# A change to a kernel

A Trainium2 kernel in raw Bass. Each change is traced through the code before it is run; then its result is given, and at the end why.

## The inputs

From the reference program:

~~~python
D_MODEL = 1024
BATCH = 1
SEQ = 512
DEPTH = 2
DEC_BATCH = 8
DEC_SEQ = 8
PAST_LEN = 4096
PAGE_SIZE = 128
D_PLE = 256
D_FF = 2816
D_HALF = D_MODEL // 2
H_A = 4
DK_A = D_HALF // H_A
DV_A = D_HALF // H_A
H_B = 4
DK_B = D_HALF // 2 // H_B
DV_B = D_HALF // H_B
GLA_RANK = 16
GLA_GATE_NORM = 16.0
H_C = 4
DK_C = D_MODEL // H_C
DV_C = 2 * D_MODEL // H_C
ROPE_THETA = 10000.0
CHUNK = 64
EPS = 1e-6
N_AB_LAYERS = (DEPTH + 1) // 2
N_RET_LAYERS = DEPTH // 2
AB_SIZES = (H_A * DK_A, H_A * DK_A, H_A * DV_A, H_A * DV_A,
            H_B * DK_B, H_B * DK_B, H_B * DV_B, GLA_RANK, H_B * DV_B)
RET_SIZES = (H_C * DK_C, H_C * DK_C, H_C * DV_C, H_C * DV_C)
kernel_name = "hgrn2_gla_retnet_macaron_step"
F32 = jnp.float32
_drawn_inputs = setup_inputs
def setup_inputs(seed: int = 0) -> dict:
    key = jax.random.key(seed)
    ks = iter(jax.random.split(key, 40))
    def nrm(shape, scale):
        return jax.random.normal(next(ks), shape, F32) * scale
    def gain(shape):
        return 1.0 + nrm(shape, 0.02)
    d_ab_in = sum(AB_SIZES)
    d_ret_in = sum(RET_SIZES)
    return {
        "x_prompt": nrm((BATCH, SEQ, D_MODEL), 1.0),
        "x_sample": nrm((DEC_BATCH, DEC_SEQ, D_MODEL), 1.0),
        "state_hgrn": nrm((N_AB_LAYERS, DEC_BATCH, H_A, DK_A, DV_A), 0.5),
        "state_gla": nrm((N_AB_LAYERS, DEC_BATCH, H_B, DK_B, DV_B), 0.5),
        "state_ret": nrm((N_RET_LAYERS, DEC_BATCH, H_C, DK_C, DV_C), 0.5),
        "p_prompt": nrm((DEPTH, BATCH, SEQ, D_PLE), 1.0),
        "p_sample": nrm((DEPTH, DEC_BATCH, DEC_SEQ, D_PLE), 1.0),
        "norm_ffn1": gain((DEPTH, D_MODEL)),
        "ffn1_w_in": nrm((DEPTH, D_MODEL, 2 * D_FF), D_MODEL ** -0.5),
        "ffn1_w_out": nrm((DEPTH, D_FF, D_MODEL), D_FF ** -0.5),
        "norm_mix": gain((DEPTH, D_MODEL)),
        "ab_w_in": nrm((N_AB_LAYERS, D_MODEL, d_ab_in), D_MODEL ** -0.5),
        "ab_w_gk2": nrm((N_AB_LAYERS, GLA_RANK, H_B * DK_B), GLA_RANK ** -0.5),
        "ab_b_gk": nrm((N_AB_LAYERS, H_B * DK_B), 0.1),
        "hgrn_lb_logits": nrm((N_AB_LAYERS + 1, H_A * DK_A), 0.5),
        "ab_gn_hgrn": gain((N_AB_LAYERS, DV_A)),
        "ab_gn_gla": gain((N_AB_LAYERS, DV_B)),
        "ab_w_out": nrm((N_AB_LAYERS, H_A * DV_A + H_B * DV_B, D_MODEL), D_MODEL ** -0.5),
        "ret_w_in": nrm((N_RET_LAYERS, D_MODEL, d_ret_in), D_MODEL ** -0.5),
        "ret_gn": gain((N_RET_LAYERS, DV_C)),
        "ret_w_out": nrm((N_RET_LAYERS, H_C * DV_C, D_MODEL), (H_C * DV_C) ** -0.5),
        "norm_ffn2": gain((DEPTH, D_MODEL)),
        "ffn2_w_in": nrm((DEPTH, D_MODEL, 2 * D_FF), D_MODEL ** -0.5),
        "ffn2_w_out": nrm((DEPTH, D_FF, D_MODEL), D_FF ** -0.5),
        "norm_ple": gain((DEPTH, D_MODEL)),
        "ple_w_gate": nrm((DEPTH, D_MODEL, D_MODEL), D_MODEL ** -0.5),
        "ple_w_proj": nrm((DEPTH, D_PLE, D_MODEL), D_PLE ** -0.5),
        "norm_final": gain((D_MODEL,)),
    }
def setup_inputs(seed=0):
    import zlib
    import numpy as np
    out = dict(_drawn_inputs(seed))
    spreads = {}
    factors = {'norm_ffn1': 3.616,
     'ab_gn_hgrn': 20.274,
     'ab_gn_gla': 20.114,
     'ret_gn': 61.032,
     'norm_ffn2': 5.853,
     'norm_ple': 64.0,
     'norm_final': 9.657}
    for name, (base, spread) in spreads.items():
        noise = np.random.default_rng([zlib.crc32(name.encode()), seed]).standard_normal(out[name].shape)
        drawn = base * np.exp(spread * noise) if base else spread * noise
        out[name] = __import__('jax').numpy.asarray(drawn.astype(out[name].dtype))
    for name, factor in factors.items():
        out[name] = (out[name] * factor).astype(out[name].dtype)
    return out
~~~

## The kernel

This version passes the check below. Parts that the changes do not touch are left out, as marked.

~~~python
import numpy as np
import concourse.bass as bass
import concourse.mybir as mybir
F32 = mybir.dt.float32
F32R = mybir.dt.float32r
I32 = mybir.dt.int32
ALU = mybir.AluOpType
ACT = mybir.ActivationFunctionType
P = 128
D = 1024
NB = D // P
TP, TS = 512, 64
T = TP + TS
# ... lines 14 to 47 left out
FROM_ONE = ("taken0", "taken1", "o_done", "oss", "orms", "ot", "omixl", "kl", "turned_out", "gated", "silu",
            "hid_low", "rkv", "rmix", "rnew", "ratt", "rturned_out")
def count(name, n):
    n = n if isinstance(n, Lin) else Lin(n)
    assert n.lowest() >= 0 and (not n.k or n.lowest() > 0 or name in FROM_ONE), name
    return (n + 1 if name in FROM_ONE else n).value()
def two(ap):
    return ap.rearrange("p (a b) -> p a b", a=2)
def build(nc, d, out):
    at = [16512]
# ... lines 58 to 94 left out
    at[0] = free
# ... lines 96 to 101 left out
    at[0] = free
# ... lines 103 to 129 left out
    at[0] = free
# ... lines 131 to 158 left out
    ps = nc.alloc_psum_tensor("ps", [P, 8, 512], F32)
    sems = {}
    def S(name):
        if name not in sems:
            sems[name] = nc.alloc_semaphore(name)
        return sems[name]
# ... lines 165 to 167 left out
    block = block_cm.__enter__()
# ... lines 169 to 183 left out
    def per_group(name, ns):
        return {"sig": 4 if ns == 1 else 2, "scores": 8 * ns, "picked": 8 * ns, "qu": 8, "kl": 7, "u_up": 7,
                "l_up": 8, "turned": 2 * ns + 4, "turned_out": 2 * ns + 4, "s_step": 3, "S0_in": 16, "S_out": 32,
# ... lines 187 to 199 left out
    def group_count(name, ns, i, pair, k):
# ... lines 201 to 203 left out
        return Lin(H * per_group(name, 1) + pair * per_group(name, 2) + k)
    @block.sync
# ... lines 206 to 230 left out
    @block.tensor
    def _(pe):
        def product(bank_pair, w0, rhs, K, first_piece_col=0):
            last = None
            for k in range(K):
                w = slice((w0 + k) * P, (w0 + k + 1) * P)
# ... lines 237 to 243 left out
        def unit(n, u, rhs, K, w0=0, before=None, between=None, ks=None):
            pe.wait_ge(S("lo_made"), count("lo_made", n + 1))
            s = u.mod(2)
            pe.wait_ge(S(f"taken{s}"), count(f"taken{s}", u.div(2)))
            slot = n.mod(2)
            if before is None and between is None:
                product(s, w0, rhs, K, slot).then_inc(S("unit"), 1)
                return
            for k in ks or range(K):
                if before is not None:
                    before(k)
                w = slice((w0 + k) * P, (w0 + k + 1) * P)
                for j, (wt, r) in enumerate(((wh, 0), (wh, 1), (wl, 0))):
                    for a in range(2):
                        last = nc.tensor.matmul(
                            ps[:, 2 * s + a, 0:TH], lhsT=wt[:, slot, w],
                            rhs=rhs(r, k)[:, a * TH:(a + 1) * TH],
                            start=(k == 0 and j == 0), stop=(k == K - 1 and j == 2))
                if k == K - 1:
                    last.then_inc(S("unit"), 1)
                if between is not None and k % 2 == 1:
                    between(k // 2)
        def xin(r, k):
            return (xh, xl)[r][:, k, :]
        def hin(r, k):
# ... lines 269 to 274 left out
            last.then_inc(S("norm_sum"), 1)
        def gated_group(ns, n, u, i, pair, previous_norm, following=True):
            G = lambda name, k: group_count(name, ns, i, pair, k)
            rows = [slice(0, P)] if ns == 1 else [slice(0, 64), slice(64, P)]
            def scores(lev):
                if lev == 0:
                    ready_k(pe, ns, u, i)
                    ready_q(pe, ns, u, i)
                    ka, qa = gk[:, :], gq[:, :]
                else:
                    pe.wait_ge(S("qu"), count("qu", G("qu", lev)))
                    ka, qa = gk[:, :], qu[:, lev % 2, :]
# ... lines 287 to 292 stand in the diff
                    if j >= 2:
                        pe.wait_ge(S("picked"), count("picked", G("picked", j - 1)))
                    else:
                        pe.wait_ge(S("orms"), count("orms", G("orms", 0)))
                    for c in range(CH):
# ... lines 298 to 310 stand in the diff
                reached = early(pe, count("turned_out", G("turned_out", turn[0])))
                pe.wait_ge(S("ones"), 1)
                pe.wait_ge(S("turned_out"), reached)
                turn[0] += 1
            def turn_tiles(src, prompt):
                free_turn()
                if prompt:
                    for c in range(CH):
                        last = nc.tensor.transpose(ps[:, 7, c * P:(c + 1) * P], src[:, c * P:(c + 1) * P], ident[:, :])
                else:
                    last = nc.tensor.transpose(ps[0:TS, 7, 0:P], src[:, TP:T], ident[:, :])
                last.then_inc(S("turned"), 1)
# ... lines 323 to 330 left out
            def state_prompt():
                free_turn()
                for s in range(ns):
                    for c in range(CH):
                        last = nc.tensor.matmul(ps[rows[s], 7, c * P:(c + 1) * P], lhsT=klt[:, c, rows[s]],
                                                rhs=vt[:, s, c, :], start=True, stop=True)
                last.then_inc(S("turned"), 1)
            def state_sample():
                free_turn()
                pe.wait_ge(S("picked"), count("picked", G("picked", 8 * ns)))
                for s in range(ns):
                    pe.wait_ge(S("vm"), count("vm", G("vm", s + 1)))
                    for a in range(2):
                        last = nc.tensor.matmul(ps[rows[s], 6 + a, :], lhsT=klt[0:TS, CH, rows[s]],
                                                rhs=vm[0:TS, s, 4 * a:4 * a + 4, :], start=True, stop=True)
                last.then_inc(S("turned"), 1)
            def outputs(s):
# ... lines 348 to 352 left out
                for c in range(CH):
                    t = slice(c * P, (c + 1) * P)
                    last = nc.tensor.matmul(ps[:, 4, t], lhsT=vt[:, s, c, :], rhs=att[:, s, t],
                                            start=True, stop=(c == 0))
                    if c:
                        last = nc.tensor.matmul(ps[:, 4, t], lhsT=St[rows[s], c - 1, :], rhs=qu[rows[s], 0, t],
# ... lines 359 to 361 left out
                if s:
                    last.then_inc(S("own_tokens"), 1)
                    pe.wait_ge(S("own_tokens"), count("own_tokens", pair + 1))
                for b in range(NBAT):
                    t = slice(LS * b, LS * b + LS)
                    last = nc.tensor.matmul(ps[:, 5, t], lhsT=S0[rows[s], b, :],
                                            rhs=qu[rows[s], 0, TP + LS * b:TP + LS * b + LS],
# ... lines 369 to 371 left out
            if ns == 1:
                between = {
# ... lines 374 to 380 left out
            else:
                between = {
# ... lines 383 to 388 left out
                    (5, 0): [state_prompt], (5, 1): [state_sample, lambda: outputs(0)],
                    (5, 2): [lambda: head_norm(ns, i, pair, 0)], (5, 3): [lambda: outputs(1)],
                }
            def put_in(k):
                def run(q):
                    for step in between.get((k, q), ()):
                        step()
                return run
            for k in range(2 * ns + (2 if following else 0)):
                unit(n + k, u + k, xin, NB, between=put_in(k))
            if not following:
                for k in range(2 * ns, 2 * ns + 2):
# ... lines 401 to 408 stand in the diff
            pe.wait_ge(S("osq"), count("osq", group_count("osq", ns, i, pair, s + 1)))
            for a in range(2):
                last = nc.tensor.matmul(ps[:, 4 + a, 0:TH], lhsT=ones[:, :],
                                        rhs=hsq[max(s, 0)][:, a * TH:(a + 1) * TH], start=True, stop=True)
            last.then_inc(S("oss"), 1)
        def retention_head(n, u, i, before_last=False, last_head=False):
            R = lambda k, per: Lin(k, per, i)
            def turn_k(kk):
                pe.wait_ge(S("rturned_out"), count("rturned_out", R(kk, 6)))
                if kk == 0:
                    pe.wait_ge(S("rot_k0"), count("rot_k0", R(1, 1)))
                    pe.wait_ge(S("rot_k1"), count("rot_k1", R(1, 1)))
# ... lines 421 to 485 left out
            def mean():
# ... lines 487 to 492 left out
            def variance():
# ... lines 494 to 499 left out
            between = {
                (0, 2): [lambda: turn_k(0)], (0, 3): [lambda: scores(0)], (1, 0): [lambda: turn_k(1)],
                (1, 1): [lambda: scores(1)], (1, 3): [lambda: turn_v(0)],
                (2, 0): [lambda: scores(2)], (2, 2): [lambda: turn_v(1)],
                (3, 0): [lambda: scores(3)], (3, 2): [lambda: turn_v(2)],
                (4, 0): [lambda: outputs(0)], (4, 1): [lambda: turn_v(3)], (4, 2): [lambda: outputs(1)],
                (4, 3): [lambda: scores(4)],
                (5, 0): [own_tokens, lambda: sequence(0, 0)], (5, 1): [lambda: sequence(0, 1), lambda: outputs(2)],
                (5, 2): [lambda: sequence(1, 0)], (5, 3): [lambda: sequence(1, 1), lambda: outputs(3)],
                (6, 0): [lambda: sequence(2, 0), lambda: prompt_state(0)], (6, 1): [lambda: sequence(2, 1)],
                (6, 2): [lambda: sequence(3, 0), lambda: prompt_state(1)], (6, 3): [lambda: sequence(3, 1)],
                (7, 0): [lambda: sequence(4, 0), lambda: sequence(4, 1)],
# ... lines 512 to 518 stand in the diff
                    for step in between.get((k, q), ()):
                        step()
                return run
# ... lines 522 to 528 stand in the diff
        def projection(n, u, ready=None, between={}):
            for m in range(NB):
                wait = lambda k: pe.wait_ge(S("rmixl"), count("rmixl", ready(k)))
                if m == 0 and ready is None:
                    pe.wait_ge(S("rmixl"), count("rmixl", 4 * (H - 1)))
                unit(n + m // 2, u + m, hin, 4, w0=4 * (m % 2), before=wait if m == 0 and ready else None)
                if m in between:
                    between[m]()
        def first_unit(norm, n, u, quarter=2):
            def between(q):
                if q == quarter:
                    norm_sum(norm)
            unit(n, u, xin, NB, before=lambda k: pe.wait_ge(S("xl_made"), count("xl_made", NB * norm + k + 1)),
                 between=between)
        pe.wait_ge(S("ones"), count("ones", 1))
        for ph_ in phases:
            n, u, norm = Lin(ph_["n"]), Lin(ph_["u"]), ph_["norm"]
            if ph_["kind"] == "ffn":
                j0 = ph_["j"]
                first_unit(norm, n, u, quarter=3 if norm in (0, 4) else 2)
                for k in range(1, 4):
                    unit(n + k, u + k, xin, NB)
                for part, J in enumerate(FF_PARTS):
                    with pe.Fori(0 if part else 1, J // 2) as i:
                        for k in range(4):
                            unit(Lin(n.c + k, 4, i), Lin(u.c + k, 4, i), xin, NB)
                    n, u = n + 2 * J, u + 2 * J
                    for m in range(NB):
                        unit(n + m, u + m, hin, J,
                             before=(lambda k: pe.wait_ge(S("hid_low"), count("hid_low", j0 + k + 1))) if m == 0 else None)
                    n, u, j0 = n + NB, u + NB, j0 + J
            elif ph_["kind"] == "ab":
                pe.wait_ge(S("ident_in"), count("ident_in", 16))
                first_unit(norm, n, u)
                unit(n + 1, u + 1, xin, NB)
# ... lines 564 to 570 left out
                unit(n + 2, u + 2, xin, NB)
# ... lines 572 to 582 left out
                for m in range(2, NB):
                    unit(n + m, u + m, hin, NB)
            elif ph_["kind"] == "ret":
                first_unit(norm, n, u)
                for k in range(1, 4):
                    unit(n + k, u + k, xin, NB)
# ... lines 589 to 592 left out
            else:
                first_unit(norm, n, u)
                for m in range(1, NB):
                    unit(n + m, u + m, xin, NB)
                pe.wait_ge(S("p_low"), count("p_low", 2 * (ph_["layer"] + 1)))
                n, u = n + NB, u + NB
                for m in range(NB):
                    unit(n + m // 4, u + m, lambda r, k: (ph, pl)[r][:, k, :], 2, w0=2 * (m % 4))
        norm_sum(8)
    @block.scalar
    def _(act):
        def split(n, used):
            if n.c >= N_PIECES:
                return
            r = n.mod(NRAW)
            act.wait_ge(S(f"landed{r}"), count(f"landed{r}", Lin(16 * (n.c // NRAW + 1), 16 * n.k // NRAW, n.i)))
            act.wait_ge(S("unit"), count("unit", used))
            nc.scalar.activation(wh[:, n.mod(2), :], raw[:, r, :], ACT.Copy).then_inc(S("hi_made"), 1)
# ... lines 611 to 626 left out
        def gated_group(ns, n, u, i, pair, previous, following):
            G = lambda name, k: group_count(name, ns, i, pair, k)
            rounds = [0]
            def turn_out(dst, prompt):
                rounds[0] += 1
                act.wait_ge(S("turned"), count("turned", G("turned", rounds[0])))
                if prompt:
                    src = ps[:, 7, :].rearrange("p (c k) -> p c k", c=CH)
                    nc.scalar.activation(dst[:, 0:CH, :], src, ACT.Copy).then_inc(S("turned_out"), 1)
                else:
                    nc.scalar.activation(dst[0:TS, CH, :], ps[0:TS, 7, 0:P], ACT.Copy).then_inc(S("turned_out"), 1)
# ... lines 638 to 665 left out
            elif ns == 1:
                heads_high(*previous)
            step(1)
            if ns == 2:
                turn_out(vt[:, 1], True)
                turn_out(vt[:, 1], False)
                heads_high(*previous)
# ... lines 673 to 687 left out
            if ns == 2:
                head_root(ns, i, pair, 0)
# ... lines 690 to 703 left out
            nc.scalar.activation(s2[:, :], s1[:, :], ACT.Exp, scale=-1.0).then_inc(S("gk_ln"), 1)
            act.wait_ge(S("gk_ln"), count("gk_ln", 3 * p + 2))
            nc.scalar.activation(s1[:, :], s2[:, :], ACT.Ln, bias=1.0).then_inc(S("gk_ln"), 1)
        def decay_exp(p):
            act.wait_ge(S("gk_min"), count("gk_min", p + 1))
            nc.scalar.activation(decay[:, p, :], gkz[p], ACT.Exp, scale=1.0 / 16).then_inc(S("decay"), 1)
        def key_sigmoids():
            nc.scalar.activation(s1[:, :], kz[:, :], ACT.Sigmoid).then_inc(S("sig"), 1)
            nc.scalar.activation(s2[:, :], kz[:, :], ACT.Sigmoid, scale=-1.0).then_inc(S("sig"), 1)
        def query_sigmoid():
            nc.scalar.activation(gq[:, :], qz[:, :], ACT.Sigmoid).then_inc(S("sig"), 1)
        def head_root(ns, i, pair, s):
            G = lambda name, k: group_count(name, ns, i, pair, k)
# ... lines 717 to 725 stand in the diff
                nc.scalar.activation(dst, hout[r], ACT.Copy).then_inc(S("omixh"), 1)
        def retention_head(n, u, i, before_last=False, last_head=False):
            R = lambda k, per: Lin(k, per, i)
            o = 8 if last_head else 12
            def step(k):
                split(n + (k + 2), u + (k + 1 if k < o else o + 2 * (k - o + 1)))
            def turned_v(vb):
                act.wait_ge(S("rturned"), count("rturned", R(3 + vb, 6)))
                nc.scalar.activation(rvt[:, 0:CH, vb * P:(vb + 1) * P],
                                     ps[:, 7, :].rearrange("p (c k) -> p c k", c=CH), ACT.Copy)
                nc.scalar.activation(rvt[0:TS, CH, vb * P:(vb + 1) * P], ps[0:TS, 6, 0:P], ACT.Copy)\
                    .then_inc(S("rturned_out"), 1)
            def silu(gb):
# ... lines 739 to 806 left out
        for ph_ in phases:
            n, u, norm = Lin(ph_["n"]), Lin(ph_["u"]), ph_["norm"]
            norm_root(norm)
            def x_new(k):
                act.wait_ge(S(f"taken{(u + k).mod(2)}"), count(f"taken{(u + k).mod(2)}", (u + k).div(2) + 1))
            if ph_["kind"] == "ffn":
                j0 = ph_["j"]
                for part, J in enumerate(FF_PARTS):
                    with act.Fori(0, J // 2) as i:
                        for k in range(2):
                            nn, uu = Lin(n.c + 2 * k, 4, i), Lin(u.c + 2 * k, 4, i)
                            j = Lin(j0 + k, 2, i)
                            split(nn + 2, uu + 1)
# ... lines 820 to 829 stand in the diff
                        if part == 2:
                            norm_prep(norm + 1, m, lambda: x_new(m))
                    n, u = n + NB, u + NB
            elif ph_["kind"] == "ab":
                split(n + 2, u + 1)
                split(n + 3, u + 2)
                act.wait_ge(S(f"taken{(u + 1).mod(2)}"), count(f"taken{(u + 1).mod(2)}", (u + 1).div(2) + 1))
                key_sigmoids()
                split(n + 4, u + 3)
                act.wait_ge(S(f"taken{(u + 2).mod(2)}"), count(f"taken{(u + 2).mod(2)}", (u + 2).div(2) + 1))
                query_sigmoid()
                n, u = n + 3, u + 3
                gated_group(1, n, u, 0, None, None, "hgrn")
                with act.Fori(1, H - 1) as i:
                    gated_group(1, Lin(n.c, 4, i, 1), Lin(u.c, 4, i, 1), i, None,
                                (1, i, None, -1), "hgrn")
                gated_group(1, n + 4 * (H - 1), u + 4 * (H - 1), H - 1, None,
                            (1, H - 2, None, 0), "gla")
                n, u = n + 4 * H, u + 4 * H
# ... lines 849 to 856 stand in the diff
                    norm_prep(norm + 1, m, lambda: x_new(m))
            elif ph_["kind"] == "ret":
                for k in range(4):
                    split(n + (k + 2), u + (k + 1))
                with act.Fori(0, H - 2) as i:
                    retention_head(Lin(n.c + 4, N_RET, i), Lin(u.c + 4, 12 + NB, i), i)
                retention_head(n + (4 + (H - 2) * N_RET), u + (4 + (H - 2) * (12 + NB)), H - 2, before_last=True)
                n, u = n + (H - 1) * N_RET, u + (4 + (H - 1) * (12 + NB) - NB)
                retention_head(n, u, H - 1, last_head=True)
                u = u + (8 + 2 * NB)
                for m in range(NB):
                    if m % 2 == 1:
# ... lines 869 to 885 left out
    @block.vector
    def _(dve):
        def split(n):
            if n.c >= N_PIECES:
                return
            dve.wait_ge(S("hi_made"), count("hi_made", n + 1))
            nc.vector.tensor_tensor(wl[:, n.mod(2), :], raw[:, n.mod(NRAW), :], wh[:, n.mod(2), :], ALU.subtract)\
                .then_inc(S("lo_made"), 1)
# ... lines 894 to 896 left out
        def scaled(dst, u):
            dve.wait_ge(S("unit"), count("unit", u + 1))
            nc.vector.tensor_tensor(two(dst), pair_of(u), two(rinv[:, :]), ALU.mult).then_inc(S(f"taken{u.mod(2)}"), 1)
        def add_to_x(m, u, scale):
            dve.wait_ge(S("unit"), count("unit", u + 1))
# ... lines 902 to 913 left out
        def gated_group(ns, n, u, i, pair, previous, following):
            G = lambda name, k: group_count(name, ns, i, pair, k)
            U = gU[:, :] if ns == 1 else decay[:, pair, :]
            def picked(lev):
                for s in range(ns):
# ... lines 919 to 926 left out
                    if lev == 0:
# ... lines 928 to 930 left out
                        nc.vector.tensor_tensor(att[0:TS, s, TP:T], smp, ident[0:TS, 0:TS], ALU.mult)\
                            .then_inc(S("picked"), 1)
                        continue
                    dve.wait_ge(S("picked"), count("picked", G("picked", j)))
# ... lines 935 to 938 left out
                    last.then_inc(S("picked"), 1)
# ... lines 940 to 956 left out
            def invert(quarter):
                if previous:
                    root_inverse(*previous, quarter)
            def gate_scaled(s):
                scaled(gate[:, s, :], u + (ns + s))
            def gated(s):
                dve.wait_ge(S("sig"), count("sig", G("sig", 4 if ns == 1 else s + 1)))
                nc.vector.tensor_tensor(gate[:, s, :], gate[:, s, :], s1[:, :], ALU.mult).then_inc(S("gate"), 1)
# ... lines 965 to 967 left out
            picked(0)
            split(n + 2)
            scaled(vf[:, :], u)
            picked(1)
# ... lines 972 to 976 left out
            picked(2)
            invert(2)
            level(4)
            if ns == 2:
# ... lines 981 to 984 left out
                picked(3)
                level(5)
                heads_output(*previous)
                split(n + 4)
                gate_scaled(0)
                gated(0)
                picked(4)
# ... lines 992 to 994 left out
                picked(5)
                level(7)
                gated(1)
            else:
                picked(3)
                invert(3)
                level(5)
                if previous:
                    heads_output(*previous)
                else:
                    decay_min(1)
                picked(4)
# ... lines 1007 to 1009 left out
                picked(5)
                level(7)
                gated(0)
            picked(6)
# ... lines 1014 to 1016 left out
            picked(7)
# ... lines 1018 to 1026 left out
            for c in range(CH):
# ... lines 1028 to 1035 left out
                last.then_inc(S("turned_out" if c == CH - 1 else "s_step"), 1)
# ... lines 1037 to 1041 left out
            nc.vector.tensor_tensor(Sn[:, :, :].rearrange("p (a b) k -> p a (b k)", a=2),
                                    Sn[:, :, :].rearrange("p (a b) k -> p a (b k)", a=2), ps[:, 6:8, :], ALU.add)\
                .then_inc(S("turned_out"), 1)
            if following == "hgrn":
                keys_ready(i, 1)
            if following:
# ... lines 1048 to 1051 left out
                else:
                    dve.wait_ge(S("unit"), count("unit", u + (2 * ns + 2)))
# ... lines 1054 to 1059 left out
                                           op0=ALU.min, op1=ALU.subtract).then_inc(S("gk_min"), 1)
        def keys_ready(i, ahead):
            h = i + ahead
            dve.wait_ge(S("sig"), count("sig", group_count("sig", 1, i, None, 4 * ahead + 2)))
            nc.vector.tensor_scalar(gU[:, :], s1[:, :], one_lb_at(h), lb_at(h), ALU.mult, ALU.add)
            nc.vector.tensor_scalar(gk[:, :], s2[:, :], one_lb_at(h), None, ALU.mult).then_inc(S("k_ready"), 1)
        def queries_ready(i, ahead):
            dve.wait_ge(S("sig"), count("sig", group_count("sig", 1, i, None, 4 * ahead + 3)))
            nc.vector.tensor_tensor(gq[:, :], gq[:, :], qz[:, :], ALU.mult).then_inc(S("q_ready"), 1)
        def root_inverse(ns, i, pair, s, quarter):
            r = quarter * ns // 4
            q = s - ns + 1 + r
            w = ns * T // 4
# ... lines 1073 to 1081 stand in the diff
                                               in1=hsq[r], op0=ALU.mult, op1=ALU.mult).then_inc(S("ot"), 1)
                dve.wait_ge(S("ot"), count("ot", G("ot", q + 1)))
                nc.vector.tensor_tensor(hout[r], hout[r], gate[:, r, :], ALU.mult).then_inc(S("omix"), 1)
        def one_lb_at(i):
            return bounds[:, 1, i, :]
        def lb_at(i):
            return bounds[:, 0, i, :]
        def queries_keys(n, u, R, norm_steps=None):
            tail = norm_steps or [lambda: None] * 3
            def rotate(dst, second, first, k):
                dve.wait_ge(S(f"taken{(u + k).mod(2)}"), count(f"taken{(u + k).mod(2)}", (u + k).div(2) + 1))
                nc.vector.tensor_tensor(dst[:, 0, :], rz[:, 0, :], cosT[:, :], ALU.mult)
                nc.vector.tensor_tensor(rtd[:, :], rz[:, 1, :], sinT[:, :], ALU.mult).then_inc(S("rot_a"), 1)
                dve.wait_ge(S("rot_a"), count("rot_a", R(first, 2)))
                nc.vector.tensor_tensor(dst[:, 0, :], dst[:, 0, :], rtd[:, :], ALU.subtract).then_inc(S(second), 1)
            tail[0]()
            split(n + 2)
            scaled(rz[:, 0, :], u)
# ... lines 1100 to 1107 stand in the diff
            scaled(rz[:, 0, :], u + 2)
            split(n + 5)
            scaled(rz[:, 1, :], u + 3)
            rotate(rk, "rot_k0", 2, 3)
        def retention_head(n, u, i, before_last=False, last_head=False):
            R = lambda k, per: Lin(k, per, i)
            def picked(j):
                dve.wait_ge(S("rscores"), count("rscores", R(j + 1, 5)))
                if j == 0:
                    dve.wait_ge(S("ctab_in"), count("ctab_in", R(16, 16)))
                if j < 4:
                    nc.vector.tensor_tensor(ratt[:, RAT[j]:RAT[j] + TP - P * j], ps[:, 4 + j % 2, 0:TP - P * j],
                                            Dm[:, 0:TP - P * j], ALU.mult).then_inc(S("ratt"), 1)
# ... lines 1121 to 1129 left out
            for k in range(4):
                split(n + (k + 2))
                picked(k)
# ... lines 1133 to 1135 left out
            for gb in range(4):
# ... lines 1137 to 1139 left out
                if gb == 0:
                    picked(4)
                if gb >= 2:
                    dve.wait_ge(S("rgate"), count("rgate", R(gb - 1, 4)))
                else:
                    dve.wait_ge(S("rturned"), count("rturned", R(5 + gb, 6)))
                scaled(rv[:, gb % 2, :], u + (4 + gb))
            def summed():
                dve.wait_ge(S("ro_out"), count("ro_out", R(5, 5)))
                nc.vector.tensor_tensor(rsum, ro[:, 0, :], ro[:, 1, :], ALU.add).then_inc(S("rsummed"), 1)
                for vb in (2, 3):
                    dve.wait_ge(S("rsummed"), count("rsummed", R(vb - 1, 3)))
                    nc.vector.tensor_tensor(rsum, rsum, ro[:, vb, :], ALU.add).then_inc(S("rsummed"), 1)
            def centred():
                dve.wait_ge(S("rmean"), count("rmean", R(1, 1)))
                for vb in range(4):
# ... lines 1156 to 1176 stand in the diff
                        split(n + (10 + m // 2))
# ... lines 1178 to 1190 stand in the diff
                if m % 2 == 1:
                    split(n + (14 + m // 2))
                add_to_x(m, u + (12 + m), 1.0)
        dve.wait_ge(S("small_in"), count("small_in", 32))
        nc.vector.memset(eps, EPS).then_inc(S("eps"), 1)
        nc.vector.tensor_tensor(lbmax, logits[:, 0:4], logits[:, 4:8], ALU.max).then_inc(S("lb"), 1)
        dve.wait_ge(S("lb"), count("lb", 1))
        nc.vector.tensor_tensor(lbe[:, 0:4], logits[:, 0:4], lbmax, ALU.subtract)
        nc.vector.tensor_tensor(lbe[:, 4:8], logits[:, 4:8], lbmax, ALU.subtract).then_inc(S("lb_shift"), 1)
        dve.wait_ge(S("lb_exp"), count("lb_exp", 1))
        nc.vector.tensor_tensor(lbs, lbe[:, 0:4], lbe[:, 4:8], ALU.add).then_inc(S("lb"), 1)
        dve.wait_ge(S("lb"), count("lb", 2))
        nc.vector.reciprocal(lbs, lbs).then_inc(S("lb"), 1)
# ... lines 1204 to 1217 left out
                dve.wait_ge(S("sqsum"), count("sqsum", m - 1))
                nc.vector.tensor_tensor(sqsum[:, :], sqsum[:, :], sq[:, m % 2, :], ALU.add)\
                    .then_inc(S("sqsum"), 1)
        for ph_ in phases:
            n, u, norm = Lin(ph_["n"]), Lin(ph_["u"]), ph_["norm"]
            norm_inverse(norm)
            if ph_["kind"] == "ffn":
                j0 = ph_["j"]
                for part, J in enumerate(FF_PARTS):
                    with dve.Fori(0, J // 2) as i:
                        for k in range(2):
                            nn, uu = Lin(n.c + 2 * k, 4, i), Lin(u.c + 2 * k, 4, i)
                            j = Lin(j0 + k, 2, i)
# ... lines 1231 to 1243 stand in the diff
                        add_to_x(m, u + m, 0.5)
                        if part == 2 and m:
                            norm_low(norm + 1, m - 1)
                    n, u = n + NB, u + NB
                norm_low(norm + 1, NB - 1)
            elif ph_["kind"] == "ab":
                dve.wait_ge(S("masks_in"), count("masks_in", 16))
                dve.wait_ge(S("ident_in"), count("ident_in", 16))
                split(n + 2)
                dve.wait_ge(S("unit"), count("unit", u + 1))
                nc.vector.tensor_tensor(two(lr[0:16, :]), ps[0:16, 2 * u.mod(2):2 * u.mod(2) + 2, 0:TH],
                                        two(rinv[0:16, :]), ALU.mult).then_inc(S(f"taken{u.mod(2)}"), 1)
                split(n + 3)
# ... lines 1257 to 1260 left out
                                            ALU.add).then_inc(S("gkz_out"), 1)
                keys_ready(0, 0)
                split(n + 4)
                scaled(qz[:, :], u + 2)
                queries_ready(0, 0)
                n, u = n + 3, u + 3
                gated_group(1, n, u, 0, None, None, "hgrn")
                with dve.Fori(1, H - 1) as i:
                    gated_group(1, Lin(n.c, 4, i, 1), Lin(u.c, 4, i, 1), i, None,
                                (1, i, None, -1), "hgrn")
                gated_group(1, n + 4 * (H - 1), u + 4 * (H - 1), H - 1, None,
                            (1, H - 2, None, 0), "gla")
                n, u = n + 4 * H, u + 4 * H
# ... lines 1274 to 1282 stand in the diff
                    add_to_x(m, u + m, 1.0)
                    if m:
                        norm_low(norm + 1, m - 1)
                norm_low(norm + 1, NB - 1)
            elif ph_["kind"] == "ret":
                dve.wait_ge(S("rope_in"), count("rope_in", 32))
                queries_keys(n, u, lambda k, per: Lin(k))
                with dve.Fori(0, H - 2) as i:
                    retention_head(Lin(n.c + 4, N_RET, i), Lin(u.c + 4, 12 + NB, i), i)
                retention_head(n + (4 + (H - 2) * N_RET), u + (4 + (H - 2) * (12 + NB)), H - 2, before_last=True)
                n, u = n + (H - 1) * N_RET, u + (4 + (H - 1) * (12 + NB) - NB)
                retention_head(n, u, H - 1, last_head=True)
# ... lines 1295 to 1301 left out
            else:
# ... lines 1303 to 1314 left out
                for m in range(NB):
                    if m % 4 == 3:
                        split(n + (m // 4 + 2))
                    dve.wait_ge(S("unit"), count("unit", u + (m + 1)))
# ... lines 1319 to 1332 left out
    @block.gpsimd
    def _(pool):
# ... lines 1335 to 1345 left out
        def gated_group(ns, u, i, pair, previous):
            G = lambda name, k: group_count(name, ns, i, pair, k)
            U = gU[:, :] if ns == 1 else decay[:, pair, :]
            reached = early(pool, count("turned_out", G("turned_out", 0)))
            pool.wait_ge(S("ones"), 1)
            pool.wait_ge(S("turned_out"), reached)
# ... lines 1352 to 1354 left out
            else:
                pool.dma_start(S0[:, :, :], d["s_gla"][pair]).then_inc(S("S0_in"), 16)
# ... lines 1357 to 1363 left out
            for lev in range(1, NLEV + 1):
# ... lines 1365 to 1367 left out
                if lev > 1:
                    if lev > 3:
                        pool.wait_ge(S("scores"), count("scores", G("scores", (lev - 1) * ns)))
                    elif lev == 2:
                        pool.wait_ge(S("turned_out"), count("turned_out", G("turned_out", 0)))
# ... lines 1373 to 1382 left out
                if lev == 4:
                    for s in range(ns):
                        pool.wait_ge(S("turned_out"), count("turned_out", G("turned_out", 2 * s + 2)))
# ... lines 1386 to 1392 left out
            reached = early(pool, count("turned_out", G("turned_out", 2 * ns + 3)))
            pool.wait_ge(S("ones"), 1)
            pool.wait_ge(S("turned_out"), reached)
            dst = out["hgrn_p"][i] if ns == 1 else out["gla_p"][pair]
            pool.dma_start(dst, St[:, CH - 1, :]).then_inc(S("S_out"), 16)
            reached = early(pool, count("turned_out", G("turned_out", 2 * ns + 4)))
            pool.wait_ge(S("ones"), 1)
            pool.wait_ge(S("turned_out"), reached)
            dst = out["hgrn_s"][i] if ns == 1 else out["gla_s"][pair]
            pool.dma_start(dst, Sn[:, :, :]).then_inc(S("S_out"), 16)
        def heads_low(ns, i, pair, s):
            G = lambda name, k: group_count(name, ns, i, pair, k)
            for r in range(ns):
# ... lines 1406 to 1409 left out
                else:
                    hi, lo = hid[0][:, 4 + 2 * pair + q, :], hid[1][:, 4 + 2 * pair + q, :]
# ... lines 1412 to 1422 left out
        def retention_head(u, i, before_last=False, last_head=False):
            R = lambda k, per: Lin(k, per, i)
# ... lines 1425 to 1466 left out
            if not last_head:
                rotate(u + 8, lambda k, per: R(k + per, per), rq, 1, 1, "rot_q1")
# ... lines 1469 to 1472 left out
            if not last_head:
                rotate(u + 8, lambda k, per: R(k + per, per), rk, 3, 2, "rot_k1")
            pool.wait_ge(S("rSt_stored"), count("rSt_stored", R(16, 16)))
        nc.gpsimd.memset(ones[:, :], 1.0).then_inc(S("ones"), 1)
        for ph_ in phases:
# ... lines 1478 to 1500 left out
            elif ph_["kind"] == "ret":
# ... lines 1502 to 1509 left out
                rotate(u0, lambda k, per: Lin(k), rq, 1, 1, "rot_q1")
                rotate(u0, lambda k, per: Lin(k), rk, 3, 2, "rot_k1")
# ... lines 1512 to 1525 left out
def _weight_stream(a):
# ... lines 1527 to 1544 left out
    for layer in range(2):
# ... lines 1546 to 1558 left out
        else:
            w_in, w_out = a["ret_w_in"][0], a["ret_w_out"][0]
            def project(h, *parts):
                for base, per in parts:
                    for k in range(per):
                        put(_tiles(w_in, 0, NB, base + (h * per + k) * P))
# ... lines 1565 to 1581 left out
def _feature_major(prompt, sample, width):
    both = np.concatenate([prompt.reshape(TP, width), sample.reshape(TS, width)], 0)
# ... lines 1584 to 1587 left out
    for lev in range(NLEV):
# ... lines 1589 to 1653 left out
~~~

## The check

Each version is built for the chip and then run in the instruction-level simulator with its race detector on. The run must end, and the outputs must be finite and agree with the reference within bounds. A version can fail by a data race, a semaphore race, a deadlock, NaN or inf, wrong values, a read of memory that it has not written, or a refusal by the build. The simulator fills memory that was never written with NaN and refuses most reads of bytes that still belong to an earlier tile. The race detector takes semaphore waits and drains, with what follows from them, as order. Queue order serves between TensorE's matmuls and transposes, except in the row-tile case below; on another engine it does not order a compute instruction's write after an earlier compute instruction's read, whatever the distance. It also counts as data races, when nothing orders them, two engines on one PSUM bank and 32-partition quadrant, reads included; two matmuls from different row tiles of one tiling mode into one bank and quadrant; and two Pool instructions in which different Q7 cores both read or both write the same 16 partitions, the cores being counted from each operand's start partition. A wait on an engine's compute instruction covers its earlier compute instructions. Most reads of SBUF or PSUM bytes last written under another tensor's name are refused, padding included.

## Change 1, to the kernel above

~~~diff
--- before.py
+++ after.py
@@ -287,6 +287,17 @@
                     if lev > 1:
                         pe.wait_ge(S("kl"), count("kl", G("kl", lev - 1)))
                         ka = kl[:, lev % 2, :]
+                def sample(s):
+                    o = 256 * s + 64 * lev
+                    return nc.tensor.matmul(ps[0:TS, 6, o:o + TS], lhsT=ka[rows[s], TP:T], rhs=qa[rows[s], TP:T],
+                                            start=True, stop=True)
+                if ns == 2 and lev <= 3:
+                    if lev:
+                        pe.wait_ge(S("picked"), count("picked", G("picked", 2 * lev)))
+                    else:
+                        pe.wait_ge(S("turned_out"), count("turned_out", G("turned_out", 0)))
+                    for s in range(2):
+                        sample(s)
                 for s in range(ns):
                     j = lev * ns + s
                     bank = 4 + j % 2
@@ -298,13 +309,10 @@
                         t = slice(c * P, (c + 1) * P)
                         last = nc.tensor.matmul(ps[:, bank, t], lhsT=ka[rows[s], t], rhs=qa[rows[s], t],
                                                 start=True, stop=True)
-                    if lev <= 3:
-                        t = slice(TP, T)
-                        o = 256 * s + 64 * lev
+                    if ns == 1 and lev <= 3:
                         if j:
                             pe.wait_ge(S("picked"), count("picked", G("picked", j)))
-                        last = nc.tensor.matmul(ps[0:TS, 6, o:o + TS], lhsT=ka[rows[s], t], rhs=qa[rows[s], t],
-                                                start=True, stop=True)
+                        last = sample(s)
                     last.then_inc(S("scores"), 1)
             turn = [0]
             def free_turn():
@@ -401,8 +409,9 @@
                     unit(n + k, u + k, hin, NB, ks=range(NB - 2), between=put_in(k), before=mixed)
                     put_in(k)(3)
                 head_norm(ns, i, pair, 1)
-                for k in range(2 * ns, 2 * ns + 2):
-                    unit(n + k, u + k, hin, NB, ks=range(NB - 2, NB), before=mixed)
+                for block in (NB - 2, NB - 1):
+                    for k in range(2 * ns, 2 * ns + 2):
+                        unit(n + k, u + k, hin, NB, ks=[block], before=mixed)
         def mixed(k):
             pe.wait_ge(S("omixl"), count("omixl", k + 1))
         def head_norm(ns, i, pair, s):
@@ -512,7 +521,7 @@
                 (7, 1): [lambda: sequence(5, 0), lambda: sequence(5, 1)],
                 (7, 2): [lambda: sequence(6, 0), lambda: sequence(6, 1)],
                 (7, 3): [lambda: sequence(7, 0), lambda: sequence(7, 1)],
-                (9, 0): [mean], (10, 1): [variance],
+                (9, 0): [mean], (10, 0): [variance],
             }
             def put_in(k):
                 def run(q):
@@ -522,7 +531,7 @@
             for k in range(8 if last_head else 12):
                 unit(n + k, u + k, xin, NB, between=put_in(k))
             if last_head:
-                projection(n + 8, u + 8, between={1: mean, 4: variance})
+                projection(n + 8, u + 8, between={0: mean, 3: variance})
                 projection(n + 12, u + (8 + NB), ready=lambda k: Lin(4 * (H - 1) + k + 1))
             elif not before_last:
                 projection(n + 12, u + 12, ready=lambda k: R(k + 1, 4))
@@ -717,9 +726,9 @@
             act.wait_ge(S("oss"), count("oss", G("oss", s + 1)))
             nc.scalar.activation(two(hsq[max(s, 0)]), ps[:, 4:6, 0:TH], ACT.Sqrt, bias=eps, scale=1.0 / P)\
                 .then_inc(S("orms"), 1)
-        def heads_high(ns, i, pair, s):
+        def heads_high(ns, i, pair, s, heads=None):
             G = lambda name, k: group_count(name, ns, i, pair, k)
-            for r in range(ns):
+            for r in heads or range(ns):
                 q = s - ns + 1 + r
                 act.wait_ge(S("omix"), count("omix", G("omix", q + 1)))
                 dst = hid[0][:, i + q, :] if ns == 1 else hid[0][:, 4 + 2 * pair + q, :]
@@ -820,10 +829,10 @@
                             act.wait_ge(S(f"taken{uu.mod(2)}"), count(f"taken{uu.mod(2)}", uu.div(2) + 1))
                             act.wait_ge(S("gated"), count("gated", j))
                             nc.scalar.activation(fs[:, k, :], fa[:, k, :], ACT.Silu).then_inc(S("silu"), 1)
-                            split(nn + 3, uu + 2)
                             act.wait_ge(S("gated"), count("gated", j + 1))
                             dst = hid[0][:, i * 2 + k, :]
                             nc.scalar.activation(dst, ff[:, k, :], ACT.Copy).then_inc(S("hid_high"), 1)
+                            split(nn + 3, uu + 2)
                     n, u, j0 = n + 2 * J, u + 2 * J, j0 + J
                     for m in range(NB):
                         split(n + (m + 2), u + (m + 1))
@@ -849,8 +858,9 @@
                 gated_group(2, n, u, None, 0, (1, H - 1, None, 0), "gla")
                 n, u = n + N_GLA, u + N_GLA
                 gated_group(2, n, u, None, 1, (2, None, 0, 1), None)
+                heads_high(2, None, 1, 1, heads=[0])
                 head_root(2, None, 1, 1)
-                heads_high(2, None, 1, 1)
+                heads_high(2, None, 1, 1, heads=[1])
                 n, u = n + 4, u + 4
                 for m in range(NB):
                     split(n + (m + 2), u + (m + 1))
@@ -1073,9 +1083,9 @@
             o = quarter * w - r * T
             dve.wait_ge(S("orms"), count("orms", group_count("orms", ns, i, pair, q + 1)))
             nc.vector.reciprocal(hsq[r][:, o:o + w], hsq[r][:, o:o + w]).then_inc(S("orr"), 1)
-        def heads_output(ns, i, pair, s):
+        def heads_output(ns, i, pair, s, heads=None):
             G = lambda name, k: group_count(name, ns, i, pair, k)
-            for r in range(ns):
+            for r in heads or range(ns):
                 q = s - ns + 1 + r
                 dve.wait_ge(S("orr"), count("orr", G("orr", 4 * (q + 1) // ns)))
                 nc.vector.scalar_tensor_tensor(out=hout[r], in0=hout[r], scalar=gnormA if ns == 1 else gnormB,
@@ -1100,8 +1110,8 @@
             tail[1]()
             split(n + 3)
             scaled(rz[:, 1, :], u + 1)
+            tail[2]()
             rotate(rq, "rot_q0", 1, 1)
-            tail[2]()
             split(n + 4)
             dve.wait_ge(S("rot_q0"), count("rot_q0", R(1, 1)))
             dve.wait_ge(S("rot_q1"), count("rot_q1", R(1, 1)))
@@ -1156,21 +1166,20 @@
                     nc.vector.scalar_tensor_tensor(out=two(ro[:, vb, :]), in0=ps[:, 4:6, 0:TH], scalar=-1.0 / 512,
                                                    in1=two(ro[:, vb, :]), op0=ALU.mult, op1=ALU.add)\
                         .then_inc(S("rcent"), 1)
-            def gated(then=lambda vb: None):
+            def gated():
                 dve.wait_ge(S("rgate"), count("rgate", R(4, 4)))
                 for vb in range(4):
                     dve.wait_ge(S("rsq"), count("rsq", R(vb + 1, 4)))
                     nc.vector.scalar_tensor_tensor(out=ro[:, vb, :], in0=ro[:, vb, :], scalar=gnormR[:, vb:vb + 1],
                                                    in1=rg[:, vb, :], op0=ALU.mult, op1=ALU.mult)\
                         .then_inc(S("rnorm"), 1)
+            def normed():
                 dve.wait_ge(S("rrms"), count("rrms", R(1, 1)))
                 nc.vector.reciprocal(rr, rr).then_inc(S("rrr"), 1)
                 dve.wait_ge(S("rrr"), count("rrr", R(1, 1)))
                 for vb in range(4):
                     dve.wait_ge(S("rnorm"), count("rnorm", R(vb + 1, 4)))
                     nc.vector.tensor_tensor(ro[:, vb, :], ro[:, vb, :], rr, ALU.mult).then_inc(S("rmix"), 1)
-                for vb in range(4):
-                    then(vb)
             if last_head:
                 def projected(m):
                     if m % 2 == 1:
@@ -1178,13 +1187,16 @@
                     add_to_x(m, u + (8 + m), 1.0)
                 summed()
                 projected(0)
-                projected(1)
                 centred()
-                for m in range(2, 5):
+                gated()
+                for m in range(1, 4):
                     projected(m)
-                gated(lambda vb: projected(5 + vb) if vb < 3 else None)
+                normed()
+                for m in range(4, NB):
+                    projected(m)
                 return
-            queries_keys(n + 8, u + 8, lambda k, per: R(k + per, per), [summed, centred, gated])
+            queries_keys(n + 8, u + 8, lambda k, per: R(k + per, per),
+                         [summed, lambda: (centred(), gated()), normed])
             if before_last:
                 return
             for m in range(NB):
@@ -1231,13 +1243,13 @@
                             split(nn + 2)
                             dve.wait_ge(S("silu"), count("silu", j))
                             scaled(fa[:, k, :], uu)
-                            split(nn + 3)
                             scaled(fb[:, k, :], uu + 1)
                             dve.wait_ge(S("silu"), count("silu", j + 1))
                             dve.wait_ge(S(f"taken{(uu + 1).mod(2)}"), count(f"taken{(uu + 1).mod(2)}", (uu + 1).div(2) + 1))
                             dve.wait_ge(S("hid_low"), count("hid_low", j))
                             nc.vector.tensor_tensor(ff[:, k, :], fs[:, k, :], fb[:, k, :], ALU.mult)\
                                 .then_inc(S("gated"), 1)
+                            split(nn + 3)
                     n, u, j0 = n + 2 * J, u + 2 * J, j0 + J
                     for m in range(NB):
                         split(n + (m + 2))
@@ -1274,9 +1286,10 @@
                 gated_group(2, n, u, None, 0, (1, H - 1, None, 0), "gla")
                 n, u = n + N_GLA, u + N_GLA
                 gated_group(2, n, u, None, 1, (2, None, 0, 1), None)
-                for quarter in range(4):
-                    root_inverse(2, None, 1, 1, quarter)
-                heads_output(2, None, 1, 1)
+                for r in range(2):
+                    root_inverse(2, None, 1, 1, 2 * r)
+                    root_inverse(2, None, 1, 1, 2 * r + 1)
+                    heads_output(2, None, 1, 1, heads=[r])
                 n, u = n + 4, u + 4
                 for m in range(NB):
                     split(n + (m + 2))
~~~

### Trace

1. Hunks in order.
- PE `scores`: new `sample(s)`. For `ns == 2`, `lev <= 3`, both sample matmuls move ahead of the prompt loop, behind one wait (`picked` or `turned_out`). Touches PSUM bank 6, `ka`, `qa`, `rows[s]`, `scores`.
- PE last GLA group: units 4 and 5 are interleaved per block `NB-2`, `NB-1`. Touches `unit`, `omixl`, banks 0 to 3.
- PE retention: `variance` moves from (10,1) to (10,0). For the last head, `mean` and `variance` move to m=0 and m=3. Banks 4 and 5.
- ACT `heads_high` gains `heads`. The tail becomes high[0], root, high[1]. Semaphores `omix`, `oss`, `orms`.
- ACT and DVE FFN: `split(nn + 3)` moves to the end of the k body. `hi_made`, `lo_made`, `wh`, `wl`.
- DVE `heads_output` gains `heads`, and the tail is interleaved per r. `orr`, `ot`, `omix`.
- DVE `queries_keys`: `tail[2]` moves before `rotate`. `gated` is cut into `gated` and `normed`, and the last head is reordered. `ro`, `rr`, `rnorm`, `rmix`, `rgate`, `rsq`, `rrms`.

2. Operands of `sample` for `ns == 2`. Here `rows = [slice(0, 64), slice(64, P)]`, `TS = 64`, `o = 256*s + 64*lev`.
- lev 0: s=0 writes `ps[0:64, 6, 0:64]` from partitions 0 to 63. s=1 writes `ps[0:64, 6, 256:320]` from partitions 64 to 127.
- lev 1: columns 64:128 and 320:384. lev 3: columns 192:256 and 448:512, inside the 512 columns of the bank.
- Both have K=64 and M=64, so the tiling mode is the same. The Trainium skill, "TensorE: Matmul & The Clock Gate", states that the row tile comes from the start partition of the operands in SBUF. That gives row 0 for s=0 and row 64 for s=1.
- Both outputs lie in bank 6, quadrants 0 and 1.

3. What separated the two before? In the old code s=0's sample matmul was `last` and carried `then_inc(S("scores"), 1)`. The s=1 sample stood behind `pe.wait_ge(S("picked"), G("picked", j))` with `j = 2*lev + 1`. By the counts (8·ns each for `scores` and `picked`), that value is one pick beyond the start of the level. The DVE lines that tie that pick to `scores` are left out. A semaphore wait stood between the two row tiles all the same.

4. What separates them now? The new lines are `for s in range(2): sample(s)`.
- No wait, increment or drain lies between the two matmuls, and the returned instructions are discarded.
- The one wait precedes both, so it orders them against earlier work and not against each other.
- Does queue order serve? The check grants it between TensorE instructions "except across row tiles". It counts two matmuls from different row tiles of one mode into one bank and quadrant as a race.
- The Trainium skill, "PSUM — Partial Sum Buffer", says different row tiles cannot use one bank at once and software must synchronise them. It reports error 1004 measured at four or more fp32 columns. These writes are 64 columns wide, and disjoint columns do not help.
- The passing code guards the same case elsewhere: in `outputs`, `last.then_inc(S("own_tokens"), 1)` is followed by a wait on `own_tokens`.
- The first occurrence is `scores(0)` of the first GLA pair, in the "ab" phase of layer 0. It recurs at lev 1 to 3 and in pair 1. This is a PSUM bank conflict on every schedule.

5. Does something stop earlier in that block? `G("turned_out", 0)` is the value `free_turn` waits for at `turn[0] = 0`, and Pool waits for it at the start of the group. It is reached by the previous group's last increment, on the `Sn` add that reads `ps[:, 6:8, :]`. That closes the write-after-read on bank 6 and does not block. `G("picked", 2*lev)` means both picks of the previous level, which depend only on scores already issued. For `ns == 1` the order and the waits are unchanged.

6. The FFN change runs before the GLA groups, so it is checked for a hang. Take k=0 with nn=n, uu=u.
- ACT: `split(n+2)` waits `unit >= u+1`. Silu waits for `taken` of unit u. The copy waits `gated` j+1. Then `split(n+3)` waits `unit >= u+2`.
- DVE: `split(n+2)`, `scaled` u, `scaled` u+1, the `ff` product, then `split(n+3)` waits `hi_made >= n+4`.
- PE unit u+1 needs `lo_made >= n+2`, which is piece n+1, split on the previous trip. Unit u+2 needs piece n+2, split at the head of this trip. Unit u+3 needs piece n+3, split at the end of this trip, before DVE reaches `scaled` u+3 at k=1. No cycle forms.
- On the last trip, pieces up to n+2J+1 are split, and the m loop continues at m+2 after `n + 2*J`. Pieces stay in ascending order, one producer per semaphore.
- `wh` slot (n+3) mod 2 is still written after `unit >= u+2`. `wl` follows through `hi_made`. Both overwrites stay ordered.

7. Last GLA group on PE.
- The order is now unit 4 block 6, unit 5 block 6, unit 4 block 7 (increment), unit 5 block 7 (increment).
- The `unit` increments keep their order. Slots `u.mod(2)` differ, so the accumulation groups use banks 0 and 1 against 2 and 3, and no `start=True` falls between them.
- ACT high[0] waits `omix` G(q+1) with q=0. DVE r=0 needs `orms` G(1) from `head_root(ns, i, pair, 0)`, issued earlier. It needs `orr` G(2), given by quarters 0 and 1.
- `head_root(…, 1)` needs `oss` from `head_norm`, which precedes `mixed(6)` on PE. The printed waits admit no cycle. The producer of `osq` is left out.

8. Retention.
- `centred` and `gated` now run together. `gated` waits `rsq`, whose ACT position is left out.
- For the last head, PE `mean` follows unit m=0, and DVE runs `projected(0)`, then `centred`.
- `variance` follows m=3. Units 2 and 3 need `taken` of units 0 and 1, and `projected(1)` now comes after `gated`. A hang would need `rsq` or `rgate` to sit behind an ACT split waiting on those units, and those lines are left out.
- `normed` waits `rrms` after `projected(3)`, consistent with `variance` at m=3. All of this is in layer 1.

9. Weighing. No new buffers, operand kinds or space are added, so the build should accept the change. The FFN and HGRN parts that run first close in steps 5 and 6. The back-to-back `sample(0)` and `sample(1)` from row tiles 0 and 64 into bank 6, quadrants 0 and 1, is certain and is met in the first GLA pair of layer 0. The retention reordering is undecided on the printed lines and comes later. The forecast is a failure by data race, a PSUM bank conflict across row tiles.

Verdict before the run: it fails with a data race (chance of passing: 4 in 100).

### Result

The version failed with a data race.

~~~text
PsumBankConflict: PSUM bank conflict (core 0): PE WRITE(ps) and the earlier PE WRITE(ps) both use PSUM bank 6, partitions 0-31, and nothing orders them: the earlier instruction is PE instruction #4393 and engine PE is only synchronized with PE instructions through #4366. PSUM collision: two Tensor Engine matmuls from different row tiles (stationary operands at SBUF partitions 0 and 64, tiling mode 64x64) write the same PSUM bank quadrant (partitions 0-63 and 0-63) without ordering. The PE array runs different row tiles of one tiling mode concurrently; on trn2 this is NRT error 1004 (PSUM_COLLISION) at 4 or more fp32 columns per matmul and silently wrong sums at 1-2 columns.
Prior Instruction I-3133 :  PE Matmult wait:S[turned_out]>=25 out=[dt.float32@ps_set+3072:[[4096, 64], [1, 64]]] in=[dt.float32@gq_82_set+512:[[576, 64], [1, 64]], dt.float32@gk_79_set+512:[[576, 64], [1, 64]]] start_tensor_calc=True stop_tensor_calc=True tile_size=(64, 64) tile_position=(0, 0) 
Current Instruction I-3134 :  PE Matmult out=[dt.float32@ps_set+3328:[[4096, 64], [1, 64]]] in=[dt.float32@gq_82_set+37376:[[576, 64], [1, 64]], dt.float32@gk_79_set+37376:[[576, 64], [1, 64]]] start_tensor_calc=True stop_tensor_calc=True tile_size=(64, 64) tile_position=(64, 0) 
~~~

## Trying a fix

Step 4 found this fault. I-3133 is `sample(0)`, behind `turned_out` >= 25, and I-3134 is `sample(1)`: row tiles 0 and 64, both in bank 6. PE instruction #4393 needs a completion wait before its successor, as `own_tokens` gives `outputs`, at each level.

~~~diff
--- before.py
+++ after.py
@@ -297,6 +297,7 @@
                     else:
                         pe.wait_ge(S("turned_out"), count("turned_out", G("turned_out", 0)))
-                    for s in range(2):
-                        sample(s)
+                    sample(0).then_inc(S("sample_rows"), 1)
+                    pe.wait_ge(S("sample_rows"), count("sample_rows", 4 * pair + lev + 1))
+                    sample(1)
                 for s in range(ns):
                     j = lev * ns + s
~~~

Each `sample(1)` now waits for the completed `sample(0)`. Levels 0 to 3 of pairs 0 and 1 give counts 1 to 8, each raised by the matmul just before its wait, so this wait cannot hang. Both samples stay ahead of the prompt products. One more semaphore is needed. The larger risk is a hang the first fault hid: in the last retention head `gated` precedes `projected(1)`, and the order of its ACT producers is not printed. Chance of passing: 80 in 100.

The patched version passed the check.

The check's pass confirms the repair in the simulator, not on a chip, where the patched version was not run. It cures the fault: `sample(1)` now waits for the completion of `sample(0)`. That gives up the overlap of the two row tiles and keeps every part of the change. The hang that the forecast feared in the last retention head did not occur. The printed lines show no other place to mend.

## Why change 1 failed

The deciding rule is that different row tiles of one mode must not use one PSUM bank and quadrant together, and that software must order them. It comes from the message and from the Trainium skill, "PSUM — Partial Sum Buffer", which agree.

In the earlier kernel the wait for `G("picked", j)` stood between the two sample matmuls. It likely follows the `scores` increment that the first one carried; those DVE lines are left out.

A chip would be harmed too, by that page's measurements (not run).

The trace in hindsight. The forecast was right. Step 4 decided it, using the row tiles, bank and columns of step 2, and the run failed at the place it named: `scores(0)` of the first GLA pair.

Step 3 rested on left-out DVE lines for the link from `scores` to `picked`. Step 4's `own_tokens` parallel is only partly printed. Steps 7 and 8 left `osq`, `rsq` and `rgate` open. The trace named no second fault. The patched version keeps those reorderings and ran to its end, which settles these doubts in the simulator only.

To carry over. When two matmuls of one tiling mode but different row tiles (here operands that start at SBUF partitions 0 and 64) are reordered or lose a wait between them, check whether they write the same PSUM bank and quadrant. If so, the second must be ordered after the first one's completion, by a direct wait, by a chain of waits through another engine or by an explicit drain, since TensorE queue order and disjoint columns do not serve across row tiles.
